# A change to a kernel

A Trainium2 kernel in Tile for eight cores. Each change is traced through the code before it is run; then its result is given, and at the end why.

## The inputs

From the reference program:

~~~python
D_MODEL = 1024
BATCH = 1
SEQ = 512
DEPTH = 1
HEAD_DIM = 64
DIL_GROUPS = ((128, 1), (512, 4), (2048, 16))
N_DIL_GROUPS = 3
HEADS_PER_GROUP = 8
DIL_WIDTH = N_DIL_GROUPS * HEADS_PER_GROUP * HEAD_DIM
DIL_OUT = HEADS_PER_GROUP * HEAD_DIM
DIFF_HEADS = D_MODEL // (2 * HEAD_DIM)
DIFF_QK = DIFF_HEADS * 2 * HEAD_DIM
DIFF_V = DIFF_HEADS * 2 * HEAD_DIM
BLK = 128
NUM_BUCKETS = 32
MAX_DISTANCE = 2048
N_BIAS_HEADS = N_DIL_GROUPS * HEADS_PER_GROUP + DIFF_HEADS
IN_WIDTH = 3 * DIL_WIDTH + 2 * DIFF_QK + DIFF_V + 2 * D_MODEL
PEER_HEADS = 8
PEER_DQ = 256
PEER_DK = PEER_DQ // 2
N_KEYS = 128
N_EXPERTS = N_KEYS * N_KEYS
PEER_TOPK = 16
PEER_CHUNK = 128
NORM_EPS = 1e-6
SUBLN_EPS = 1e-5
NEG_INF = -1e30
kernel_name = 'hybrid_dilated_diff_peer_block'
_drawn_inputs = setup_float32
def setup_float32(seed: int = 0) -> dict:
    key = jax.random.key(0)
    ks = jax.random.split(key, 21)
    f32 = jnp.float32
    def nrm(k, shape, std):
        return jax.random.normal(k, shape, f32) * std
    x = nrm(ks[0], (BATCH, SEQ, D_MODEL), 1.0)
    c = nrm(ks[1], (BATCH, D_MODEL), 1.0)
    w_ada = nrm(ks[2], (DEPTH, D_MODEL, 6 * D_MODEL), 0.5 * D_MODEL ** -0.5)
    b_ada = nrm(ks[3], (DEPTH, 6 * D_MODEL), 0.02)
    norm1_g = 1.0 + nrm(ks[4], (DEPTH, D_MODEL), 0.02)
    norm2_g = 1.0 + nrm(ks[5], (DEPTH, D_MODEL), 0.02)
    w_in = nrm(ks[6], (DEPTH, D_MODEL, IN_WIDTH), D_MODEL ** -0.5)
    w_proj_a = nrm(ks[7], (DEPTH, DIL_OUT, D_MODEL), DIL_OUT ** -0.5)
    w_proj_b = nrm(ks[8], (DEPTH, DIFF_V, D_MODEL), DIFF_V ** -0.5)
    w_out = nrm(ks[9], (DEPTH, D_MODEL, D_MODEL), D_MODEL ** -0.5)
    lam_q1 = nrm(ks[10], (DEPTH, HEAD_DIM), 0.1)
    lam_k1 = nrm(ks[11], (DEPTH, HEAD_DIM), 0.1)
    lam_q2 = nrm(ks[12], (DEPTH, HEAD_DIM), 0.1)
    lam_k2 = nrm(ks[13], (DEPTH, HEAD_DIM), 0.1)
    subln_g = 1.0 + nrm(ks[14], (DEPTH, 2 * HEAD_DIM), 0.02)
    rel_bias = nrm(ks[15], (NUM_BUCKETS, N_BIAS_HEADS), 0.5)
    peer_wq = nrm(ks[16], (DEPTH, D_MODEL, PEER_HEADS * PEER_DQ), D_MODEL ** -0.5)
    peer_subkeys = nrm(ks[17], (DEPTH, 2, N_KEYS, PEER_DK), PEER_DK ** -0.5)
    peer_u = nrm(ks[18], (DEPTH, N_EXPERTS, D_MODEL), D_MODEL ** -0.5)
    peer_v = nrm(ks[19], (DEPTH, N_EXPERTS, D_MODEL), PEER_HEADS ** -0.5)
    final_g = 1.0 + nrm(ks[20], (D_MODEL,), 0.02)
    return {'x': x, 'c': c, 'w_ada': w_ada, 'b_ada': b_ada, 'norm1_g': norm1_g, 'norm2_g': norm2_g,
            'w_in': w_in, 'w_proj_a': w_proj_a, 'w_proj_b': w_proj_b, 'w_out': w_out,
            'lam_q1': lam_q1, 'lam_k1': lam_k1, 'lam_q2': lam_q2, 'lam_k2': lam_k2, 'subln_g': subln_g,
            'rel_bias': rel_bias, 'peer_wq': peer_wq, 'peer_subkeys': peer_subkeys,
            'peer_u': peer_u, 'peer_v': peer_v, 'final_g': final_g}
def setup_float32(seed=0):
    import zlib
    import numpy as np
    out = dict(_drawn_inputs(seed))
    spreads = {}
    factors = {'b_ada': 3.475,
     'norm1_g': 8.0,
     'norm2_g': 23.494,
     'lam_q1': 200.0,
     'lam_q2': 41.864,
     'lam_k2': 22.992,
     'subln_g': 24.827,
     'final_g': 23.102}
    for name, (base, spread) in spreads.items():
        noise = np.random.default_rng([zlib.crc32(name.encode()), seed]).standard_normal(out[name].shape)
        drawn = base * np.exp(spread * noise) if base else spread * noise
        out[name] = __import__('jax').numpy.asarray(drawn.astype(out[name].dtype))
    for name, factor in factors.items():
        out[name] = (out[name] * factor).astype(out[name].dtype)
    return out
def setup_inputs():
    return {k: jnp.asarray(v).astype(jnp.bfloat16) for k, v in setup_float32(0).items()}
~~~

## The kernel

This version passes the check below. Parts that the changes do not touch are left out, as marked.

~~~python
import math
import ml_dtypes
import numpy as np
import concourse.bass as bass
from concourse import mybir
BF = mybir.dt.bfloat16
HF = mybir.dt.float16
F32 = mybir.dt.float32
U32 = mybir.dt.uint32
ACT = mybir.ActivationFunctionType
ALU = mybir.AluOpType
AX = mybir.AxisListType
GROUPS = [list(range(8))]
N_BUCKETS = 32
MASK_ROW = 32
def input_shard_spec():
    allc = ("core_a", "core_b", "hbm")
    return {
        "w_ada": (None, None, allc),
        "b_ada": (None, allc),
        "peer_u": (None, allc, None),
        "peer_v": (None, allc, None),
    }
def _bucket(dist):
    d = np.maximum(dist, 0)
    ratio = np.log(np.maximum(d, 1).astype(np.float32) / np.float32(16)).astype(np.float32) / np.float32(math.log(128.0))
    large = np.minimum(16 + (ratio * np.float32(16)).astype(np.int32), 31)
    return np.where(d < 16, d, large)
# ... lines 29 to 42 left out
def kernel(tc, ins, outs):
# ... lines 44 to 49 left out
    NB = oh_np.shape[1]
# ... lines 51 to 56 left out
    iota_dram = nc.inline_tensor(np.tile(np.arange(128, dtype=np.float32)[None], (128, 1)), name="iota128")
    scr = nc.dram_tensor("bias_scr", [4, NB], BF)
# ... lines 59 to 61 left out
    ):
        def ps(shape=(128, 512), dt=F32, tag="big"):
            return pp.tile(list(shape), dt, name=tag, tag=tag, bufs={"big": 3, "S": 2, "pt": 2, "o": 1}[tag])
        eyes = gp.tile([128, 384], BF, name="eyes")
        eyeh = gp.tile([128, 128], HF, name="eyeh")
        eyef = gp.tile([128, 128], F32, name="eyef")
        iot = gp.tile([128, 128], F32, name="iot")
        ones = gp.tile([128, 128], BF, name="ones")
        uT = gp.tile([128, 8, 2048], BF, name="uT", tag="uT")
        wsh = gp.tile([128, 8, 256], HF, name="wsh")
        wsl = gp.tile([128, 8, 256], BF, name="wsl")
        mod_all = gp.tile([128, 8, 6], F32, name="mod_all")
        x2T = gp.tile([128, 8, 64], F32, name="x2T")
        n2g = gp.tile([128, 8], BF, name="n2g")
        fg = gp.tile([128, 8], BF, name="fg")
        A2 = gp.tile([128, 8], F32, name="A2")
        skT = gp.tile([128, 2, 128], BF, name="skT")
        xhat = gp.tile([128, 2, 8, 4, 64], HF, name="xhat")
        mv = mod_all[:].rearrange("p r b -> p (r b)")
        sh1, sc1, g1, sh2, sc2, g2 = (mv[:, 8 * i:8 * i + 8] for i in range(6))
        ident = eyes[:, 0:128]
        perm_b = eyes[:, 128:256]
        flip = eyes[:, 256:384]
        with tc.sbuf_pool(name="ph1", bufs=1) as p1:
            csb = p1.tile([128, 8], BF, name="csb")
            nc.sync.dma_start(out=csb[:], in_=c[0].rearrange("(b p) -> p b", p=128))
            nc.gpsimd.dma_start(out=eyes[:], in_=eye_dram[:, :])
            xnat = p1.tile([128, 4, 1024], BF, name="xnat", tag="xnat")
            for n in range(4):
                (nc.scalar, nc.sync)[n % 2].dma_start(out=xnat[:, n], in_=x[0][128 * n:128 * n + 128, :])
            wada = p1.tile([128, 8, 768], BF, name="wada", tag="wo")
# ... lines 93 to 95 left out
            bada = p1.tile([128, 6], BF, name="bada")
            nc.gpsimd.dma_start(out=bada[:], in_=ins["b_ada"][0].rearrange("(b p) -> p b", p=128))
            n1g = p1.tile([128, 8], BF, name="n1g")
            nc.gpsimd.dma_start(out=n1g[:], in_=ins["norm1_g"][0].rearrange("(b p) -> p b", p=128))
            ohs = p1.tile([33, NB], BF, name="ohs")
            nc.gpsimd.dma_start(out=ohs[:], in_=oh_dram[:, :])
            relb = p1.tile([33, 4], BF, name="relb")
            relc = p1.tile([33, 4], BF, name="relc")
# ... lines 104 to 108 left out
            lamq = p1.tile([1, 4, 64], BF, name="lamq")
            for i, k in enumerate(("lam_q1", "lam_k1", "lam_q2", "lam_k2")):
                nc.gpsimd.dma_start(out=lamq[:, i], in_=ins[k][:, :])
            subg = p1.tile([128, 1], BF, name="subg")
            nc.gpsimd.dma_start(out=subg[:], in_=ins["subln_g"][0].rearrange("(p o) -> p o", o=1))
            wA = p1.tile([128, 8, 9, 64], BF, name="wA")
            wD = p1.tile([128, 8, 3, 128], BF, name="wD")
            wg = p1.tile([128, 8, 2, 128], BF, name="wg")
# ... lines 117 to 121 left out
            VE, AE = mybir.EngineType.DVE, mybir.EngineType.Activation
            with tc.manual_schedule(engines={VE, AE, mybir.EngineType.PE, mybir.EngineType.SP}):
                th = p1.tile([128, 8], F32, name="th")
                cond = p1.tile([128, 8], F32, name="cond")
                ch = p1.tile([128, 8, 2], BF, name="ch")
                ssq = p1.tile([128, 4], F32, name="ssq")
                rn = p1.tile([128, 4], F32, name="rn")
                mhalf = p1.tile([128, 4], F32, name="mhalf")
                permf = p1.tile([128, 128], F32, name="permf")
# ... lines 131 to 137 left out
                for n in range(4):
                    if n % 2:
                        junk = p1.tile([128, 1024], BF, name="junk", tag="t2", bufs=1)
                        nc.scalar.activation(junk[:], xnat[:, n, :], ACT.Square, accum_out=ssq[:, n:n + 1])
                    else:
                        junkv = p1.tile([128, 1024], BF, name="junkv", tag="t1", bufs=1)
# ... lines 144 to 146 left out
                nc.vector.tensor_copy(permf[:], perm_b)
                nc.vector.tensor_copy(eyef[:], ident)
                nc.vector.tensor_copy(eyeh[:], ident)
                rexp = p1.tile([128, 4, 128], F32, name="rexp", tag="t1", bufs=1)
                nc.vector.tensor_copy(rexp[:], rn[:].unsqueeze(2).to_broadcast([128, 4, 128]))
                pts = []
                def xpose(db):
                    pt = ps(tag=("S", "pt", "S", "pt", "big", "big", "S", "pt")[db])
                    for n in range(4):
                        nc.tensor.matmul(pt[:, 128 * n:128 * n + 128], lhsT=xnat[:, n, 128 * db:128 * db + 128], rhs=perm_b, start=True, stop=True)
                    pts.append(pt)
                for db in range(6):
                    xpose(db)
                prb = ps(tag="big")
# ... lines 161 to 166 left out
                xpose(6)
                xpose(7)
                modc = p1.tile([128, 6], F32, name="modc")
                xown = p1.tile([128, 8, 64], BF, name="xown")
                xr = p1.tile([128, 8, 512], F32, name="xr", tag="xr")
                rbc = p1.tile([128, 512], F32, name="rbc", tag="t3")
                nc.scalar.copy(rbc[:], prb[:])
                for db in range(8):
                    nc.scalar.copy(xown[:, db, :], pts[db][:, bass.ds(acp * 64, 64)])
                    nc.vector.tensor_tensor(xr[:, db, :], pts[db][:], rbc[:], op=ALU.mult)
                    if db == 0:
                        nc.vector.tensor_reduce(modc[:], pm[:], axis=AX.X, op=ALU.add)
                        nc.vector.tensor_tensor(modc[:], modc[:], bada[:], op=ALU.add)
                        nc.vector.tensor_copy(wA[0:1, 0, :, 0:1], modc[0:1, 0:1].unsqueeze(2).to_broadcast([1, 9, 1]))
                        nc.vector.tensor_copy(wD[0:1, 0, 1:3, 0:1], modc[0:1, 0:1].unsqueeze(2).to_broadcast([1, 2, 1]))
                with tc.collective(replica_groups=GROUPS, shared_outs=[mod_all[:]], sems=1) as cc:
                    cc.remote_dma_broadcast_einops(mod_all[:], modc[:], remote_sem=cc.sems[0], repeat="R p f -> S p R f")
                    cc.wait_inc(cc.sems[0], 16, acquire=[mod_all[:]])
                nc.vector.tensor_scalar(relc[:], relb[:], 8.0, None, op0=ALU.mult)
                bvec = p1.tile([4, NB], BF, name="bvec")
                for k in range(3):
                    w = min(512, NB - 512 * k)
                    pt = ps(tag="o")
                    nc.tensor.matmul(pt[0:4, 0:w], lhsT=relc[:], rhs=ohs[:, 512 * k:512 * k + w], start=True, stop=True)
                    nc.scalar.copy(bvec[:, 512 * k:512 * k + w], pt[0:4, 0:w])
                for e in range(1, 3):
                    nc.sync.dma_start(out=wD[:, :, e, :], in_=wDv[:, :, e, bass.ds(sp * 128, 128)])
                nc.sync.dma_start(out=scr[:, :], in_=bvec[:])
                for s_, e in enumerate((0, 1, 3, 4, 2, 5, 6, 7, 8)):
                    nc.sync.dma_start(out=wA[:, :, s_, :], in_=wAv[:, :, e, bass.ds(sp * 64, 64)])
                Td = p1.tile([128, 512], BF, name="Td")
                T0 = p1.tile([128, 256], BF, name="T0")
                T1 = p1.tile([128, 128], BF, name="T1")
                T2 = p1.tile([128, 128], BF, name="T2")
                nc.sync.dma_start(out=Td[:], in_=bass.AP(scr, 3 * NB, [[1, 128], [1, 512]]))
                nc.sync.dma_start(out=T0[:], in_=bass.AP(scr, 639, [[1, 128], [1, 256]]))
                nc.sync.dma_start(out=T1[:], in_=bass.AP(scr, NB + 1022, [[1, 32], [0, 4], [1, 128]]))
                nc.sync.dma_start(out=T2[:], in_=bass.AP(scr, 2 * NB + 1181, [[1, 32], [0, 4], [1, 128]]))
                for gi in range(2):
                    nc.sync.dma_start(out=wg[:, :, gi, :], in_=wgv[:, :, gi, bass.ds(sp * 128, 128)])
                nc.sync.dma_start(out=n2g[:], in_=ins["norm2_g"][0].rearrange("(b p) -> p b", p=128))
                nc.sync.dma_start(out=fg[:], in_=ins["final_g"].rearrange("(b p) -> p b", p=128))
                nc.sync.dma_start(out=iot[:], in_=iota_dram[:, :])
                sk = p1.tile([128, 2, 128], BF, name="sk")
                nc.sync.dma_start(out=sk[:], in_=ins["peer_subkeys"][0].rearrange("s k d -> k s d"))
                wqT = p1.tile([128, 2, 1024], BF, name="wqT")
                wpa = p1.tile([128, 4, 1024], BF, name="wpa", tag="xnat")
                wpb = p1.tile([128, 8, 1024], BF, name="wpb", tag="xr")
                wo = p1.tile([128, 8, 1024], BF, name="wo", tag="wo")
# ... lines 216 to 222 left out
                A1 = p1.tile([128, 8], F32, name="A1")
                nc.vector.scalar_tensor_tensor(A1[:], sc1, 1.0, n1g[:], op0=ALU.add, op1=ALU.mult)
                hh_ = p1.tile([128, 8, 512], HF, name="hh")
                hl_ = p1.tile([128, 8, 512], BF, name="hl")
                for db in range(8):
                    t = p1.tile([128, 512], F32, name="ht", tag="ht", bufs=2)
# ... lines 229 to 231 left out
                lprod = p1.tile([1, 2, 64], F32, name="lprod")
                lsum = p1.tile([1, 2], F32, name="lsum")
# ... lines 234 to 236 left out
                lneg = p1.tile([1, 1], F32, name="lneg")
                nc.vector.scalar_tensor_tensor(lneg[:], lsum[:, 1:2], -(0.8 - 0.6), lsum[:, 0:1], op0=ALU.add, op1=ALU.subtract)
                nlam = p1.tile([128, 1], F32, name="nlam")
                onef = p1.tile([1, 128], F32, name="onef")
                nc.vector.memset(onef[:], 1.0)
                pl = ps((128, 1), tag="pt")
                nc.tensor.matmul(pl[:], lhsT=onef[:], rhs=lneg[:], start=True, stop=True)
                nc.vector.tensor_copy(nlam[:], pl[:])
                sgs = p1.tile([128, 1], F32, name="sgs")
                nc.vector.tensor_scalar(sgs[:], subg[:], 1.0 - (0.8 - 0.6), None, op0=ALU.mult)
            def wblk(b, db):
                if b < 3:
                    return wA[:, db, 2 * b:2 * b + 2, :].rearrange("p e c -> p (e c)")
                return wD[:, db, b - 3, :]
            qah = p1.tile([64, 6, 512], HF, name="qah")
            qal = p1.tile([64, 6, 512], BF, name="qal")
            qdh = p1.tile([128, 2, 512], HF, name="qdh")
            qdl = p1.tile([128, 2, 512], BF, name="qdl")
            def proj(blocks):
                acc = {b: ps() for b in blocks}
                for db in range(8):
                    for b in blocks:
                        nc.tensor.matmul(acc[b][:], lhsT=wblk(b, db), rhs=hh_[:, db, :], start=(db == 0), stop=False)
                        nc.tensor.matmul(acc[b][:], lhsT=wblk(b, db), rhs=hl_[:, db, :], start=False, stop=(db == 7))
                for b in blocks:
                    if b < 3:
                        for u in range(2):
                            src = acc[b][64 * u:64 * u + 64, :]
                            nc.scalar.copy(qah[:, 2 * b + u, :], src)
                            nc.vector.tensor_tensor(qal[:, 2 * b + u, :], src, qah[:, 2 * b + u, :], op=ALU.subtract)
                    else:
                        nc.scalar.copy(qdh[:, b - 3, :], acc[b][:])
                        nc.vector.tensor_tensor(qdl[:, b - 3, :], acc[b][:], qdh[:, b - 3, :], op=ALU.subtract)
            vd = p1.tile([128, 4, 128], HF, name="vd")
            oas = p1.tile([64, 8, 64], HF, name="oas")
            oasv = oas[:].rearrange("p s t -> p (s t)")
            obs = p1.tile([128, 8, 64], HF, name="obs")
            obsv = obs[:].rearrange("p s t -> p (s t)")
            def dil_tile(n):
                wk = 32 * (n + 1)
                a0 = 0 if n else 128
                S = ps(tag="S")
                c1, c2 = 256, 256 + wk
                rows = slice(128 * n, 128 * n + 128)
                t0v = T0[:, a0:256].rearrange("p (j l m) -> p j m l", l=32, m=4)
                kr = slice(128 * n - 128 + a0, 128 * n + 128)
                prods = ((qah, qah), (qah, qal), (qal, qah))
                for i_, (qt, kt) in enumerate(prods):
                    nc.tensor.matmul(S[:, a0:256], lhsT=qt[:, 0, rows], rhs=kt[:, 2, kr], start=(i_ == 0), stop=False, skip_group_check=True)
                nc.tensor.matmul(S[:, a0:256], lhsT=flip, rhs=t0v, start=False, stop=True, skip_group_check=True)
                nc.tensor.matmul(S[:, c1:c1 + wk], lhsT=flip, rhs=T1[:, 96 - 32 * n:128], start=False, stop=False, skip_group_check=True)
                nc.tensor.matmul(S[:, c2:c2 + wk], lhsT=flip, rhs=T2[:, 96 - 32 * n:128], start=False, stop=False, skip_group_check=True)
                for (qi, ki, cc_) in ((1, 3, c1), (4, 5, c2)):
                    for (qt, kt) in prods:
                        for m in range(4):
                            mr = slice(128 * n + 32 * m, 128 * n + 32 * m + 32)
                            kk = kt[:, ki, :].rearrange("p (n m l) -> p n m l", n=4, m=4)[:, 0:n + 1, m, :]
                            nc.tensor.matmul(S[32 * m:32 * m + 32, cc_:cc_ + wk], lhsT=qt[:, qi, mr], rhs=kk, start=False, stop=True, skip_group_check=True, tile_position=(0, 32 * m))
                w = c2 + wk
                mx = p1.tile([128, 1], F32, name="mx", bufs=4)
                den = p1.tile([128, 1], F32, name="den", bufs=4)
                P = p1.tile([128, 512], HF, name="P", bufs=2)
                nc.vector.reduce_max(mx[:], S[:, a0:w], axis=AX.X)
                nc.vector.tensor_scalar(mx[:], mx[:], -0.125, None, op0=ALU.mult)
                nc.scalar.activation(P[:, a0:w], S[:, a0:w], ACT.Exp, bias=mx[:], scale=0.125, accum_out=den[:])
                nc.vector.reciprocal(den[:], den[:])
                nc.vector.tensor_scalar(P[:, a0:w], P[:, a0:w], den[:], None, op0=ALU.mult)
                pt = ps((128, 4, 128), HF, tag="pt")
                for j in range(0 if n else 1, 2):
                    nc.tensor.transpose(pt[:, j, :], P[:, 128 * j:128 * j + 128], eyeh[:])
                for j in range(2):
                    nc.tensor.transpose(pt[0:wk, 2 + j, :], P[:, c1 + wk * j:c1 + wk * j + wk], eyeh[:])
                PT = p1.tile([128, 4, 128], HF, name="PT", bufs=2)
                nc.vector.tensor_copy(PT[:, (0 if n else 1):2, :], pt[:, (0 if n else 1):2, :])
                nc.scalar.copy(PT[0:wk, 2:4, :], pt[0:wk, 2:4, :])
                oaT = ps((64, 128), tag="o")
                first = True
                for j in range(0 if n else 1, 2):
                    nc.tensor.matmul(oaT[:], lhsT=v0[:, n - 1 + j, :], rhs=PT[:, j, :], start=first, stop=False, skip_group_check=True)
                    first = False
                for j in range(2):
                    for m in range(4):
                        nc.tensor.matmul(oaT[:, 32 * m:32 * m + 32], lhsT=v12[0:wk, m, 64 * j:64 * j + 64], rhs=PT[0:wk, 2 + j, 32 * m:32 * m + 32], start=False, stop=(j == 1), skip_group_check=True)
                nc.scalar.copy(oasv[:, rows], oaT[:])
            def dif_tile(n):
                w = 128 * (n + 1)
                rows = slice(128 * n, 128 * n + 128)
                Ps, dens = [], []
                for t in range(2):
                    S = ps(tag="S")
                    pr = slice(64 * t, 64 * t + 64)
                    tdv = Td[:, 384 - 128 * n:512].rearrange("p (j l m) -> p j m l", l=32, m=4)
                    for i_, (qt, kt) in enumerate(((qdh, qdh), (qdh, qdl), (qdl, qdh))):
                        nc.tensor.matmul(S[:, 0:w], lhsT=qt[pr, 0, rows], rhs=kt[pr, 1, 0:w], start=(i_ == 0), stop=False, skip_group_check=True)
                    nc.tensor.matmul(S[:, 0:w], lhsT=flip, rhs=tdv, start=False, stop=True, skip_group_check=True)
                    mx = p1.tile([128, 1], F32, name="mx", bufs=4)
                    den = p1.tile([128, 1], F32, name="dend", bufs=4)
                    P = p1.tile([128, 512], F32, name="Pd", bufs=4)
                    nc.vector.reduce_max(mx[:], S[:, 0:w], axis=AX.X)
                    nc.vector.tensor_scalar(mx[:], mx[:], -0.125, None, op0=ALU.mult)
                    nc.scalar.activation(P[:, 0:w], S[:, 0:w], ACT.Exp, bias=mx[:], scale=0.125, accum_out=den[:])
                    nc.vector.reciprocal(den[:], den[:])
                    Ps.append(P)
                    dens.append(den)
                nc.vector.tensor_tensor(dens[1][:], dens[1][:], nlam[:], op=ALU.mult)
                nc.vector.tensor_scalar(Ps[0][:, 0:w], Ps[0][:, 0:w], dens[0][:], None, op0=ALU.mult)
                Wc = p1.tile([128, 512], BF, name="Wc", bufs=2)
                nc.vector.scalar_tensor_tensor(Wc[:, 0:w], Ps[1][:, 0:w], dens[1][:], Ps[0][:, 0:w], op0=ALU.mult, op1=ALU.add)
                pt = ps((128, 4, 128), BF, tag="pt")
                for j in range(n + 1):
                    nc.tensor.transpose(pt[:, j, :], Wc[:, 128 * j:128 * j + 128], ident)
                WT = p1.tile([128, 4, 128], BF, name="WT", bufs=2)
                nc.scalar.copy(WT[:, 0:n + 1, :], pt[:, 0:n + 1, :])
                ob = ps((128, 128), tag="o")
                for j in range(n + 1):
                    nc.tensor.matmul(ob[:], lhsT=WT[:, j, :], rhs=vd[:, j, :], start=(j == 0), stop=(j == n))
                so = p1.tile([128, 1], F32, name="so", bufs=2)
                jo = p1.tile([128, 128], BF, name="jo", bufs=2)
                nc.scalar.activation(jo[:], ob[:], ACT.Square, accum_out=so[:])
                nc.vector.tensor_scalar(so[:], so[:], 1.0 / 128, 1e-5, op0=ALU.mult, op1=ALU.add)
                nc.gpsimd.tensor_tensor(so[:], so[:], mhalf[:, 0:1], op=ALU.pow)
                on = p1.tile([128, 128], HF, name="on", bufs=2)
                nc.vector.tensor_scalar(on[:], ob[:], so[:], None, op0=ALU.mult)
                pt = ps((128, 128), HF, tag="pt")
                nc.tensor.transpose(pt[:], on[:], eyeh[:])
                nc.scalar.activation(obsv[:, rows], pt[:], ACT.Copy, scale=sgs[:])
            proj([3, 4])
            pv = ps((128, 4, 128))
            for n in range(4):
                for db in range(8):
                    nc.tensor.matmul(pv[:, n, :], lhsT=hh_[:, db, 128 * n:128 * n + 128], rhs=wD[:, db, 2, :], start=(db == 0), stop=(db == 7), skip_group_check=True)
            nc.scalar.copy(vd[:], pv[:])
            pt = ps((128, 2, 128), BF, tag="pt")
            for p_ in range(2):
                nc.tensor.transpose(pt[:, p_, :], sk[:, p_, :], ident)
            nc.vector.tensor_copy(skT[:], pt[:])
            for d2 in range(4):
                pw = ps((128, 2, 256))
                for b in range(2):
                    for p_ in range(2):
                        db = 2 * d2 + b
                        nc.tensor.matmul(pw[:, b, 128 * p_:128 * p_ + 128], lhsT=wqT[:, p_, 128 * db:128 * db + 128], rhs=skT[:, p_, :], start=True, stop=True, skip_group_check=True)
                nc.scalar.copy(wsh[:, 2 * d2:2 * d2 + 2, :], pw[:])
                nc.vector.tensor_tensor(wsl[:, 2 * d2:2 * d2 + 2, :], pw[:], wsh[:, 2 * d2:2 * d2 + 2, :], op=ALU.subtract)
# ... lines 381 to 384 left out
            proj([0, 1, 2])
            v0 = p1.tile([128, 4, 64], HF, name="v0")
            v12 = p1.tile([128, 4, 128], HF, name="v12")
# ... lines 388 to 395 left out
            v12T = p1.tile([128, 4, 4, 32], HF, name="v12T")
            nc.scalar.copy(v12T[:], pv[:].rearrange("p (n m l) -> p m n l", n=4, m=4))
            pvt = ps((128, 4, 128), HF, tag="pt")
            for m in range(4):
                nc.tensor.transpose(pvt[:, m, :], v12T[:, m].rearrange("p n l -> p (n l)"), eyeh[:])
            nc.vector.tensor_copy(v12[:], pvt[:])
            dil_tile(3)
# ... lines 403 to 405 left out
            tgs = p1.tile([128, 8, 2, 64], HF, name="tgs")
            for gi in range(2):
                pg = ps()
                for db in range(8):
                    nc.tensor.matmul(pg[:], lhsT=wg[:, db, gi, :], rhs=hh_[:, db, :], start=(db == 0), stop=(db == 7))
                nc.scalar.activation(tgs[:, :, gi, :], pg[:].rearrange("p (s t) -> p s t", s=8), ACT.Tanh, scale=0.5)
            oaR = p1.tile([64, 8, 64], HF, name="oaR")
            obR = p1.tile([128, 8, 64], HF, name="obR")
            tg = p1.tile([128, 8, 2, 64], HF, name="tg")
            with tc.collective(replica_groups=GROUPS, shared_outs=[oaR[:], tg[:]], sems=2) as cc:
                cc.remote_dma_broadcast_einops(oaR[:], oas[:], remote_sem=cc.sems[0], rearrange="R p S f -> S p R f")
                cc.remote_dma_broadcast_einops(tg[:].rearrange("p s g t -> p s (g t)"), tgs[:].rearrange("p s g t -> p s (g t)"), remote_sem=cc.sems[1], rearrange="R p S f -> S p R f")
                cc.wait_inc(cc.sems[0], 16, acquire=[oaR[:]])
                cc.wait_inc(cc.sems[1], 16, acquire=[tg[:]])
            with tc.collective(replica_groups=GROUPS, shared_outs=[obR[:]], sems=1) as cc:
                cc.remote_dma_broadcast_einops(obR[:], obs[:], remote_sem=cc.sems[0], rearrange="R p S f -> S p R f")
                cc.wait_inc(cc.sems[0], 16, acquire=[obR[:]])
            oaP = p1.tile([128, 4, 64], HF, name="oaP")
            oav = oaR[:].rearrange("p (k two) t -> p k two t", two=2)
            for i in range(2):
                nc.vector.tensor_copy(oaP[64 * i:64 * i + 64], oav[:, :, i, :])
            ma = p1.tile([128, 8, 64], F32, name="ma")
            mb = p1.tile([128, 8, 64], F32, name="mb")
            mg = p1.tile([128, 8, 64], HF, name="mg")
            pa = ps((128, 8, 64))
            for b in range(8):
                for k in range(4):
                    nc.tensor.matmul(pa[:, b, :], lhsT=wpa[:, k, 128 * b:128 * b + 128], rhs=oaP[:, k, :], start=(k == 0), stop=(k == 3))
            nc.vector.scalar_tensor_tensor(ma[:], tg[:, :, 0], 1.0, pa[:], op0=ALU.add, op1=ALU.mult)
            nc.vector.scalar_tensor_tensor(A2[:], sc2, 1.0, n2g[:], op0=ALU.add, op1=ALU.mult)
            g1h = p1.tile([128, 8], F32, name="g1h")
            nc.vector.tensor_scalar(g1h[:], g1, 0.5, None, op0=ALU.mult)
            for hf in range(2):
                sl = slice(4 * hf, 4 * hf + 4)
                pb_ = ps((128, 4, 64))
                for b in range(4):
                    for k in range(8):
                        nc.tensor.matmul(pb_[:, b, :], lhsT=wpb[:, k, 512 * hf + 128 * b:512 * hf + 128 * b + 128], rhs=obR[:, k, :], start=(k == 0), stop=(k == 7))
                nc.vector.scalar_tensor_tensor(mb[:, sl], tg[:, sl, 1], 1.0, pb_[:], op0=ALU.add, op1=ALU.mult)
                nc.vector.tensor_tensor(mg[:, sl], ma[:, sl], mb[:, sl], op=ALU.add)
            sq2 = p1.tile([128, 8, 64], BF, name="sq2")
            pn = ps((128, 64), tag="o")
            for hf in range(2):
                pmx = ps((128, 4, 64))
                for b in range(4):
# ... lines 451 to 458 left out
            r2 = p1.tile([128, 64], F32, name="r2")
            dum = p1.tile([128, 1], F32, name="dum")
# ... lines 461 to 465 left out
            xh = p1.tile([128, 8, 64], HF, name="xh")
            with tc.collective(replica_groups=GROUPS, shared_outs=[xhat[:, 0], xhat[:, 1]], sems=2) as cc:
# ... lines 468 to 471 left out
                for hf in range(2):
                    cc.wait_inc(cc.sems[hf], 16, acquire=[xhat[:, hf]])
        with tc.sbuf_pool(name="ph2", bufs=1) as p2:
            vt = p2.tile([128, 16, 1024], BF, name="vt")
# ... lines 476 to 478 left out
            iota_x = p2.tile([128, 128, 16], BF, name="iota_x")
            nc.gpsimd.tensor_copy(iota_x[:], iot[:].unsqueeze(2).to_broadcast([128, 128, 16]))
            iota_a = iota_x[:, 0:16, :]
            h2 = p2.tile([128, 8, 512], HF, name="h2")
            for db in range(8):
                xv2 = xhat[:, db // 4, :, db % 4, :].rearrange("p r (g t) -> p g r t", g=4)
                h2v = h2[:, db, :].rearrange("p (g r t) -> p g r t", g=4, r=8)
                if db % 2:
                    nc.scalar.activation(h2v, xv2, ACT.Identity, bias=sh2[:, db:db + 1], scale=A2[:, db:db + 1])
                else:
                    nc.vector.tensor_scalar(h2v, xv2, A2[:, db:db + 1], sh2[:, db:db + 1], op0=ALU.mult, op1=ALU.add)
            Lrs, Grs, Gss = [], [], []
            def topk_half(hf):
                Ls = p2.tile([48, 8, 32], BF, name="Ls", bufs=2)
                for g in range(2 * hf, 2 * hf + 2):
                    sc = ps((128, 2, 128), tag="S")
# ... lines 495 to 499 left out
                    tk = p2.tile([128, 2, 16], F32, name="tk", bufs=2)
                    ik = p2.tile([128, 2, 16], U32, name="ik", bufs=2)
                    ikf = p2.tile([128, 2, 16], F32, name="ikf", bufs=2)
                    for p_ in range(2):
                        rep = p2.tile([128, 128], F32, name="rep", bufs=2)
# ... lines 505 to 510 left out
                    cand = p2.tile([128, 16, 16], F32, name="cand", bufs=2)
                    nc.vector.tensor_tensor(cand[:], tk[:, 0, :].unsqueeze(2).to_broadcast([128, 16, 16]), tk[:, 1, :].unsqueeze(1).to_broadcast([128, 16, 16]), op=ALU.add)
                    cf = cand[:].rearrange("p a b -> p (a b)")
                    rep2 = p2.tile([128, 256], F32, name="rep2", bufs=2)
                    bs = p2.tile([128, 16], F32, name="bs", bufs=2)
                    bi = p2.tile([128, 16], U32, name="bi", bufs=2)
# ... lines 517 to 521 left out
                    ab = p2.tile([128, 2, 16], U32, name="ab", bufs=2)
                    abf = p2.tile([128, 2, 16], BF, name="abf", bufs=2)
# ... lines 524 to 526 left out
                    lst = p2.tile([128, 3, 16], F32, name="lst", bufs=2)
                    nm = p2.tile([128, 1], F32, name="nm", bufs=2)
                    z = p2.tile([128, 1], F32, name="z", bufs=2)
                    tn = p2.tile([128, 16], F32, name="tn", bufs=2)
                    om = p2.tile([128, 16], F32, name="om", bufs=2)
# ... lines 532 to 538 left out
                    eqs = p2.tile([128, 2, 16, 16], F32, name="eqs", bufs=1)
                    for p_ in range(2):
                        eq = p2.tile([128, 16, 16], BF, name="eq", bufs=4)
# ... lines 542 to 547 left out
                Lr = p2.tile([128, 3, 32], BF, name="Lr", bufs=2)
                with tc.collective(replica_groups=GROUPS, shared_outs=[Lr[:, i, :] for i in range(3)], sems=3) as cc:
                    for i in range(3):
                        cc.remote_dma_broadcast_einops(Lr[:, i, :], Ls[16 * i:16 * i + 16], remote_sem=cc.sems[i], rearrange="R k S t -> S (R k) t")
                    for i in range(3):
                        cc.wait_inc(cc.sems[i], 16, acquire=[Lr[:, i, :]])
                Lrs.append(Lr)
            def gates_half(hf):
                Lr = Lrs[hf]
                Gs = p2.tile([128, 8, 16, 32], BF, name="Gs", bufs=2)
                Gsv = Gs[:].rearrange("p s i t -> p (s i) t")
                for q in range(2):
                    O1 = p2.tile([128, 128, 16], BF, name="O1", bufs=2)
                    O2 = p2.tile([128, 128, 16], BF, name="O2", bufs=2)
# ... lines 562 to 566 left out
                        pgt = ps((128, 4, 128), tag="pt")
# ... lines 568 to 571 left out
                Gr = p2.tile([128, 8, 512], BF, name="Gr", bufs=2)
                with tc.collective(replica_groups=GROUPS, shared_outs=[Gr[:]], sems=1) as cc:
                    cc.remote_dma_broadcast_einops(Gr[:], Gs[:].rearrange("p s i t -> p s (i t)"), remote_sem=cc.sems[0], rearrange="R p S f -> S p R f")
                    cc.wait_inc(cc.sems[0], 16, acquire=[Gr[:]])
                Grs.append(Gr)
            act = [[p2.tile([128, 8, 4, 32], BF, name=f"act{h}{k}") for k in range(4)] for h in range(2)]
            def dense_act():
                for i in range(16):
                    pa_ = ps()
                    for db in range(8):
                        nc.tensor.matmul(pa_[:], lhsT=uT[:, db, 128 * i:128 * i + 128], rhs=h2[:, db, :], start=(db == 0), stop=(db == 7))
                    pav = pa_[:].rearrange("p (h g r t) -> p h r g t", h=2, g=2, r=8)
                    for hf in range(2):
                        nc.scalar.activation(act[hf][i // 4][:, :, i % 4, :].rearrange("p r (g t) -> p r g t", g=2), pav[:, hf], ACT.Gelu_apprx_tanh)
            Ors = []
            def out_half(hf):
# ... lines 588 to 590 left out
                Os = p2.tile([128, 8, 8, 32], BF, name="Os", bufs=2)
# ... lines 592 to 596 left out
                Or = p2.tile([128, 8, 256], BF, name="Or", bufs=2)
                with tc.collective(replica_groups=GROUPS, shared_outs=[Or[:]], sems=1) as cc:
                    cc.remote_dma_broadcast_einops(Or[:], Os[:].rearrange("p s b t -> p s (b t)"), remote_sem=cc.sems[0], rearrange="R p S f -> S p R f")
                    cc.wait_inc(cc.sems[0], 16, acquire=[Or[:]])
                Ors.append(Or)
            oalls = []
            def final_half(hf):
# ... lines 604 to 606 left out
                x3 = p2.tile([128, 8, 32], F32, name="x3", bufs=2)
                x3g = p2.tile([128, 8, 32], F32, name="x3g", bufs=2)
                nc.vector.tensor_tensor(x3[:], psm[:], g2.unsqueeze(2).to_broadcast([128, 8, 32]), op=ALU.mult)
                nc.vector.tensor_tensor(x3[:], x3[:], x2T[:, :, 32 * hf:32 * hf + 32], op=ALU.add)
                sq3 = p2.tile([128, 8, 32], BF, name="sq3", bufs=2)
                nc.scalar.activation(sq3[:], x3[:], ACT.Square)
                nc.vector.tensor_tensor(x3g[:], x3[:], fg[:].unsqueeze(2).to_broadcast([128, 8, 32]), op=ALU.mult)
                pn = ps((128, 32), tag="pt")
                for b in range(8):
                    nc.tensor.matmul(pn[:], lhsT=ones[:], rhs=sq3[:, b, :], start=(b == 0), stop=(b == 7))
                r3 = p2.tile([128, 32], F32, name="r3", bufs=2)
# ... lines 618 to 620 left out
                x3b = p2.tile([128, 8, 32], BF, name="x3b", bufs=2)
                nc.vector.tensor_tensor(x3b[:], x3g[:], r3[:].unsqueeze(1).to_broadcast([128, 8, 32]), op=ALU.mult)
                ot = p2.tile([32, 1024], BF, name="ot", bufs=2)
                for q in range(2):
                    pf = ps((32, 512), BF, tag="pt")
# ... lines 626 to 629 left out
                with tc.collective(replica_groups=GROUPS, shared_outs=[oall], sems=1) as cc:
                    cc.remote_dma_broadcast_einops(oall, ot[:], remote_sem=cc.sems[0], repeat="R p f -> S p R f")
                    cc.wait_inc(cc.sems[0], 16, acquire=[oall])
                ov = out[0].rearrange("(n l a m) d -> m l n a d", n=4, l=32, a=2, m=2)
                for a in range(2):
# ... lines 635 to 640 left out
            oall2 = gp.tile([32, 2, 8, 1024], BF, name="oall2", tag="uT")
# ... lines 642 to 645 left out
def eyes_ap(t):
    return t[:, :]
~~~

## The check

Each version is built for the chip and then run in the instruction-level simulator with its race detector on. The run must end, and the outputs must be finite and agree with the reference within bounds. A version can fail by a data race, a semaphore race, a deadlock, NaN or inf, wrong values, a read of memory that it has not written, or a refusal by the build. The simulator fills memory that was never written with NaN and refuses most reads of bytes that still belong to an earlier tile. Tile gives a tile its slot at its first write; tiles of one tag take their slots in the order in which the code first writes them, while other ready work may be reordered; a deadlock over slots is found when the kernel is built. The race detector takes semaphore waits and drains, with what follows from them, as order. Queue order serves between TensorE's matmuls and transposes, except in the row-tile case below; on another engine it does not order a compute instruction's write after an earlier compute instruction's read, whatever the distance. It also counts as data races, when nothing orders them, two engines on one PSUM bank and 32-partition quadrant, reads included; two matmuls from different row tiles of one tiling mode into one bank and quadrant; and two Pool instructions in which different Q7 cores both read or both write the same 16 partitions, the cores being counted from each operand's start partition. A wait on an engine's compute instruction covers its earlier compute instructions. Most reads of SBUF or PSUM bytes last written under another tensor's name are refused, padding included.

## Change 1, to the kernel above

~~~diff
--- before.py
+++ after.py
@@ -149,6 +149,7 @@
                 nc.vector.tensor_copy(eyeh[:], ident)
                 rexp = p1.tile([128, 4, 128], F32, name="rexp", tag="t1", bufs=1)
                 nc.vector.tensor_copy(rexp[:], rn[:].unsqueeze(2).to_broadcast([128, 4, 128]))
+                nc.vector.tensor_scalar(relc[:], relb[:], 8.0, None, op0=ALU.mult)
                 pts = []
                 def xpose(db):
                     pt = ps(tag=("S", "pt", "S", "pt", "big", "big", "S", "pt")[db])
@@ -164,13 +165,19 @@
                 for b in range(6):
                     for k in range(8):
                         nc.tensor.matmul(pm[:, b, :], lhsT=wada[:, k, 128 * b:128 * b + 128], rhs=ch[:, k, :], start=(k == 0), stop=(k == 7))
-                xpose(6)
-                xpose(7)
                 modc = p1.tile([128, 6], F32, name="modc")
                 xown = p1.tile([128, 8, 64], BF, name="xown")
                 xr = p1.tile([128, 8, 512], F32, name="xr", tag="xr")
                 rbc = p1.tile([128, 512], F32, name="rbc", tag="t3")
                 nc.scalar.copy(rbc[:], prb[:])
+                bvec = p1.tile([4, NB], BF, name="bvec")
+                for k in range(3):
+                    w = min(512, NB - 512 * k)
+                    pt = ps(tag="big")
+                    nc.tensor.matmul(pt[0:4, 0:w], lhsT=relc[:], rhs=ohs[:, 512 * k:512 * k + w], start=True, stop=True)
+                    nc.scalar.copy(bvec[:, 512 * k:512 * k + w], pt[0:4, 0:w])
+                xpose(6)
+                xpose(7)
                 for db in range(8):
                     nc.scalar.copy(xown[:, db, :], pts[db][:, bass.ds(acp * 64, 64)])
                     nc.vector.tensor_tensor(xr[:, db, :], pts[db][:], rbc[:], op=ALU.mult)
@@ -182,33 +189,27 @@
                 with tc.collective(replica_groups=GROUPS, shared_outs=[mod_all[:]], sems=1) as cc:
                     cc.remote_dma_broadcast_einops(mod_all[:], modc[:], remote_sem=cc.sems[0], repeat="R p f -> S p R f")
                     cc.wait_inc(cc.sems[0], 16, acquire=[mod_all[:]])
-                nc.vector.tensor_scalar(relc[:], relb[:], 8.0, None, op0=ALU.mult)
-                bvec = p1.tile([4, NB], BF, name="bvec")
-                for k in range(3):
-                    w = min(512, NB - 512 * k)
-                    pt = ps(tag="o")
-                    nc.tensor.matmul(pt[0:4, 0:w], lhsT=relc[:], rhs=ohs[:, 512 * k:512 * k + w], start=True, stop=True)
-                    nc.scalar.copy(bvec[:, 512 * k:512 * k + w], pt[0:4, 0:w])
+                nc.sync.dma_start(out=scr[:, :], in_=bvec[:])
                 for e in range(1, 3):
                     nc.sync.dma_start(out=wD[:, :, e, :], in_=wDv[:, :, e, bass.ds(sp * 128, 128)])
-                nc.sync.dma_start(out=scr[:, :], in_=bvec[:])
                 for s_, e in enumerate((0, 1, 3, 4, 2, 5, 6, 7, 8)):
                     nc.sync.dma_start(out=wA[:, :, s_, :], in_=wAv[:, :, e, bass.ds(sp * 64, 64)])
-                Td = p1.tile([128, 512], BF, name="Td")
-                T0 = p1.tile([128, 256], BF, name="T0")
-                T1 = p1.tile([128, 128], BF, name="T1")
-                T2 = p1.tile([128, 128], BF, name="T2")
-                nc.sync.dma_start(out=Td[:], in_=bass.AP(scr, 3 * NB, [[1, 128], [1, 512]]))
-                nc.sync.dma_start(out=T0[:], in_=bass.AP(scr, 639, [[1, 128], [1, 256]]))
-                nc.sync.dma_start(out=T1[:], in_=bass.AP(scr, NB + 1022, [[1, 32], [0, 4], [1, 128]]))
-                nc.sync.dma_start(out=T2[:], in_=bass.AP(scr, 2 * NB + 1181, [[1, 32], [0, 4], [1, 128]]))
+                    if s_ == 3:
+                        Td = p1.tile([128, 512], BF, name="Td")
+                        T0 = p1.tile([128, 256], BF, name="T0")
+                        T1 = p1.tile([128, 128], BF, name="T1")
+                        T2 = p1.tile([128, 128], BF, name="T2")
+                        nc.sync.dma_start(out=Td[:], in_=bass.AP(scr, 3 * NB, [[1, 128], [1, 512]]))
+                        nc.sync.dma_start(out=T0[:], in_=bass.AP(scr, 639, [[1, 128], [1, 256]]))
+                        nc.sync.dma_start(out=T1[:], in_=bass.AP(scr, NB + 1022, [[1, 32], [0, 4], [1, 128]]))
+                        nc.sync.dma_start(out=T2[:], in_=bass.AP(scr, 2 * NB + 1181, [[1, 32], [0, 4], [1, 128]]))
+                sk = p1.tile([128, 2, 128], BF, name="sk")
+                nc.sync.dma_start(out=sk[:], in_=ins["peer_subkeys"][0].rearrange("s k d -> k s d"))
                 for gi in range(2):
                     nc.sync.dma_start(out=wg[:, :, gi, :], in_=wgv[:, :, gi, bass.ds(sp * 128, 128)])
                 nc.sync.dma_start(out=n2g[:], in_=ins["norm2_g"][0].rearrange("(b p) -> p b", p=128))
                 nc.sync.dma_start(out=fg[:], in_=ins["final_g"].rearrange("(b p) -> p b", p=128))
                 nc.sync.dma_start(out=iot[:], in_=iota_dram[:, :])
-                sk = p1.tile([128, 2, 128], BF, name="sk")
-                nc.sync.dma_start(out=sk[:], in_=ins["peer_subkeys"][0].rearrange("s k d -> k s d"))
                 wqT = p1.tile([128, 2, 1024], BF, name="wqT")
                 wpa = p1.tile([128, 4, 1024], BF, name="wpa", tag="xnat")
                 wpb = p1.tile([128, 8, 1024], BF, name="wpb", tag="xr")
@@ -366,22 +367,16 @@
                 for db in range(8):
                     nc.tensor.matmul(pv[:, n, :], lhsT=hh_[:, db, 128 * n:128 * n + 128], rhs=wD[:, db, 2, :], start=(db == 0), stop=(db == 7), skip_group_check=True)
             nc.scalar.copy(vd[:], pv[:])
-            pt = ps((128, 2, 128), BF, tag="pt")
-            for p_ in range(2):
-                nc.tensor.transpose(pt[:, p_, :], sk[:, p_, :], ident)
-            nc.vector.tensor_copy(skT[:], pt[:])
-            for d2 in range(4):
-                pw = ps((128, 2, 256))
-                for b in range(2):
-                    for p_ in range(2):
-                        db = 2 * d2 + b
-                        nc.tensor.matmul(pw[:, b, 128 * p_:128 * p_ + 128], lhsT=wqT[:, p_, 128 * db:128 * db + 128], rhs=skT[:, p_, :], start=True, stop=True, skip_group_check=True)
-                nc.scalar.copy(wsh[:, 2 * d2:2 * d2 + 2, :], pw[:])
-                nc.vector.tensor_tensor(wsl[:, 2 * d2:2 * d2 + 2, :], pw[:], wsh[:, 2 * d2:2 * d2 + 2, :], op=ALU.subtract)
             dif_tile(3)
             dif_tile(2)
             dif_tile(1)
             dif_tile(0)
+            oaR = p1.tile([64, 8, 64], HF, name="oaR")
+            obR = p1.tile([128, 8, 64], HF, name="obR")
+            tg = p1.tile([128, 8, 2, 64], HF, name="tg")
+            with tc.collective(replica_groups=GROUPS, shared_outs=[obR[:]], sems=1) as cc:
+                cc.remote_dma_broadcast_einops(obR[:], obs[:], remote_sem=cc.sems[0], rearrange="R p S f -> S p R f")
+                cc.wait_inc(cc.sems[0], 16, acquire=[obR[:]])
             proj([0, 1, 2])
             v0 = p1.tile([128, 4, 64], HF, name="v0")
             v12 = p1.tile([128, 4, 128], HF, name="v12")
@@ -399,6 +394,18 @@
             for m in range(4):
                 nc.tensor.transpose(pvt[:, m, :], v12T[:, m].rearrange("p n l -> p (n l)"), eyeh[:])
             nc.vector.tensor_copy(v12[:], pvt[:])
+            pt = ps((128, 2, 128), BF, tag="pt")
+            for p_ in range(2):
+                nc.tensor.transpose(pt[:, p_, :], sk[:, p_, :], ident)
+            nc.vector.tensor_copy(skT[:], pt[:])
+            for d2 in range(4):
+                pw = ps((128, 2, 256))
+                for b in range(2):
+                    for p_ in range(2):
+                        db = 2 * d2 + b
+                        nc.tensor.matmul(pw[:, b, 128 * p_:128 * p_ + 128], lhsT=wqT[:, p_, 128 * db:128 * db + 128], rhs=skT[:, p_, :], start=True, stop=True, skip_group_check=True)
+                nc.scalar.copy(wsh[:, 2 * d2:2 * d2 + 2, :], pw[:])
+                nc.vector.tensor_tensor(wsl[:, 2 * d2:2 * d2 + 2, :], pw[:], wsh[:, 2 * d2:2 * d2 + 2, :], op=ALU.subtract)
             dil_tile(3)
             dil_tile(2)
             dil_tile(1)
@@ -409,32 +416,15 @@
                 for db in range(8):
                     nc.tensor.matmul(pg[:], lhsT=wg[:, db, gi, :], rhs=hh_[:, db, :], start=(db == 0), stop=(db == 7))
                 nc.scalar.activation(tgs[:, :, gi, :], pg[:].rearrange("p (s t) -> p s t", s=8), ACT.Tanh, scale=0.5)
-            oaR = p1.tile([64, 8, 64], HF, name="oaR")
-            obR = p1.tile([128, 8, 64], HF, name="obR")
-            tg = p1.tile([128, 8, 2, 64], HF, name="tg")
-            with tc.collective(replica_groups=GROUPS, shared_outs=[oaR[:], tg[:]], sems=2) as cc:
+            with tc.collective(replica_groups=GROUPS, shared_outs=[tg[:]], sems=1) as cc:
+                cc.remote_dma_broadcast_einops(tg[:].rearrange("p s g t -> p s (g t)"), tgs[:].rearrange("p s g t -> p s (g t)"), remote_sem=cc.sems[0], rearrange="R p S f -> S p R f")
+                cc.wait_inc(cc.sems[0], 16, acquire=[tg[:]])
+            with tc.collective(replica_groups=GROUPS, shared_outs=[oaR[:]], sems=1) as cc:
                 cc.remote_dma_broadcast_einops(oaR[:], oas[:], remote_sem=cc.sems[0], rearrange="R p S f -> S p R f")
-                cc.remote_dma_broadcast_einops(tg[:].rearrange("p s g t -> p s (g t)"), tgs[:].rearrange("p s g t -> p s (g t)"), remote_sem=cc.sems[1], rearrange="R p S f -> S p R f")
                 cc.wait_inc(cc.sems[0], 16, acquire=[oaR[:]])
-                cc.wait_inc(cc.sems[1], 16, acquire=[tg[:]])
-            with tc.collective(replica_groups=GROUPS, shared_outs=[obR[:]], sems=1) as cc:
-                cc.remote_dma_broadcast_einops(obR[:], obs[:], remote_sem=cc.sems[0], rearrange="R p S f -> S p R f")
-                cc.wait_inc(cc.sems[0], 16, acquire=[obR[:]])
-            oaP = p1.tile([128, 4, 64], HF, name="oaP")
-            oav = oaR[:].rearrange("p (k two) t -> p k two t", two=2)
-            for i in range(2):
-                nc.vector.tensor_copy(oaP[64 * i:64 * i + 64], oav[:, :, i, :])
-            ma = p1.tile([128, 8, 64], F32, name="ma")
-            mb = p1.tile([128, 8, 64], F32, name="mb")
+            ma = p1.tile([128, 8, 64], F32, name="ma", tag="t1")
+            mb = p1.tile([128, 8, 64], F32, name="mb", tag="t2")
             mg = p1.tile([128, 8, 64], HF, name="mg")
-            pa = ps((128, 8, 64))
-            for b in range(8):
-                for k in range(4):
-                    nc.tensor.matmul(pa[:, b, :], lhsT=wpa[:, k, 128 * b:128 * b + 128], rhs=oaP[:, k, :], start=(k == 0), stop=(k == 3))
-            nc.vector.scalar_tensor_tensor(ma[:], tg[:, :, 0], 1.0, pa[:], op0=ALU.add, op1=ALU.mult)
-            nc.vector.scalar_tensor_tensor(A2[:], sc2, 1.0, n2g[:], op0=ALU.add, op1=ALU.mult)
-            g1h = p1.tile([128, 8], F32, name="g1h")
-            nc.vector.tensor_scalar(g1h[:], g1, 0.5, None, op0=ALU.mult)
             for hf in range(2):
                 sl = slice(4 * hf, 4 * hf + 4)
                 pb_ = ps((128, 4, 64))
@@ -442,6 +432,20 @@
                     for k in range(8):
                         nc.tensor.matmul(pb_[:, b, :], lhsT=wpb[:, k, 512 * hf + 128 * b:512 * hf + 128 * b + 128], rhs=obR[:, k, :], start=(k == 0), stop=(k == 7))
                 nc.vector.scalar_tensor_tensor(mb[:, sl], tg[:, sl, 1], 1.0, pb_[:], op0=ALU.add, op1=ALU.mult)
+            nc.vector.scalar_tensor_tensor(A2[:], sc2, 1.0, n2g[:], op0=ALU.add, op1=ALU.mult)
+            g1h = p1.tile([128, 8], F32, name="g1h")
+            nc.vector.tensor_scalar(g1h[:], g1, 0.5, None, op0=ALU.mult)
+            oaP = p1.tile([128, 4, 64], HF, name="oaP")
+            oav = oaR[:].rearrange("p (k two) t -> p k two t", two=2)
+            for i in range(2):
+                nc.vector.tensor_copy(oaP[64 * i:64 * i + 64], oav[:, :, i, :])
+            for hf in range(2):
+                sl = slice(4 * hf, 4 * hf + 4)
+                pa = ps((128, 4, 64))
+                for b in range(4):
+                    for k in range(4):
+                        nc.tensor.matmul(pa[:, b, :], lhsT=wpa[:, k, 512 * hf + 128 * b:512 * hf + 128 * b + 128], rhs=oaP[:, k, :], start=(k == 0), stop=(k == 3))
+                nc.vector.scalar_tensor_tensor(ma[:, sl], tg[:, sl, 0], 1.0, pa[:], op0=ALU.add, op1=ALU.mult)
                 nc.vector.tensor_tensor(mg[:, sl], ma[:, sl], mb[:, sl], op=ALU.add)
             sq2 = p1.tile([128, 8, 64], BF, name="sq2")
             pn = ps((128, 64), tag="o")
@@ -483,7 +487,7 @@
             for db in range(8):
                 xv2 = xhat[:, db // 4, :, db % 4, :].rearrange("p r (g t) -> p g r t", g=4)
                 h2v = h2[:, db, :].rearrange("p (g r t) -> p g r t", g=4, r=8)
-                if db % 2:
+                if db in (2, 5):
                     nc.scalar.activation(h2v, xv2, ACT.Identity, bias=sh2[:, db:db + 1], scale=A2[:, db:db + 1])
                 else:
                     nc.vector.tensor_scalar(h2v, xv2, A2[:, db:db + 1], sh2[:, db:db + 1], op0=ALU.mult, op1=ALU.add)
~~~

### Trace

1. Hunks in order.
- Hunk 1: the `relc` multiply moves up on VectorE, after the `rexp` copy. It touches `relc` and `relb`, both [33,4].
- Hunk 2: three `bvec` matmuls and copies move ahead of `xpose(6)`, `xpose(7)`, and their PSUM tag goes from "o" (1 slot) to "big" (3 slots).
- Hunk 3: the old `bvec` block is removed. The `scr` store goes first on the SP queue, the four Toeplitz loads move inside the `wA` loop at `s_ == 3`, and the `sk` load moves up.
- Hunk 4: the `skT`/`pw` block is removed from before `dif_tile(3)`. `oaR`, `obR`, `tg` are created after `dif_tile(0)`, with the `obR` collective there.
- Hunk 5: the `skT`/`pw` block reappears after `v12`, before `dil_tile(3)`.
- Hunk 6: the two-semaphore collective becomes two with one semaphore each. `ma` takes tag "t1" and `mb` tag "t2".
- Hunk 7: the `pb_` loop comes before `oaP` and `pa`, and `pa` is split into two [128,4,64] halves.
- Hunk 8: ScalarE makes `h2` for `db in (2, 5)`, VectorE for the others.

2. `relc`. The write is `nc.vector.tensor_scalar(relc[:], relb[:], 8.0, None, op0=ALU.mult)`. `relb` is filled in lines 104 to 108, which are left out but lie before both positions. The first reader is `lhsT=relc[:]`, later in the code than the write. Does VectorE wait on something that needs VectorE? It waits only for whatever fills `relb`, and the printed lines place that ahead of the whole scheduled block. No cycle arises.

3. "big" slots under the fixed engine order. The tag list `("S", "pt", "S", "pt", "big", "big", "S", "pt")` puts `xpose(4)` and `xpose(5)` in two slots, and `prb = ps(tag="big")` takes the third. Those first two are read only in the `for db in range(8)` loop, at db 4 and 5, after the new `bvec` block. So `pt` for k=0 needs the slot of `prb`.
- ScalarE order: `nc.scalar.copy(rbc[:], prb[:])`, three `bvec` copies, then `xown`.
- TensorE order: the `prb` and `pm` matmuls, three `bvec` matmuls, `xpose(6)`, `xpose(7)`.
- Trip k=0: the matmul waits for the `rbc` copy, which waits only for the `prb` matmul.
- Trip k=1: it waits for the k=0 copy, which waits for the k=0 matmul. Trip k=2 is alike.

The slot comes from the set of free ones, so the two held slots do not block it. The chain runs forward.

4. Does `pm` hold a "big" slot too? Its creation is in lines 161 to 166, left out. `pm` is read by `tensor_reduce(modc[:], pm[:], ...)` at db 0, after the `bvec` block. Were `pm` in "big", no slot would be free for k=0 until that reduce has run. The old `bvec` used "o", created after that reduce, which is compatible with `pm` in "o" but does not prove it. The printed lines show no such holder, so this remains a residual doubt.

5. `xpose(6)` is the third "S" tile and needs the slot of `pts[0]`, released after db 0's `xown` copy and `xr` multiply. `xpose(7)` needs the slot of `pts[1]`, released after db 1. Does db 0 need anything from TensorE behind `xpose(6)`? It needs `rbc`, `pts[0]`, on VectorE `pm`, and, through the `bvec` copies ahead of its `xown` copy on ScalarE, the three `bvec` matmuls, all ahead on TensorE. Db 1 needs nothing behind `xpose(7)`. The reads at db 6 and 7 come later. This closes.

6. `bvec` shapes. With w = min(512, NB - 512k), `pt[0:4, 0:w]` fits a 2 KiB bank as fp32. The last `T2` index is 2·NB + 1181 + 31 + 127 = 2·NB + 1339, inside 4·NB. The three writes cover all NB columns before the `scr` store.

7. The SP queue. `scr[:, :]` is now stored first, waiting for the three ScalarE copies. None of those waits for an SP transfer behind it: `relb` and `ohs` come earlier, `ohs` from the GpSimd queue. The `wD` loads still follow the write `wD[0:1, 0, 1:3, 0:1]` by VectorE, which is traced in db 0.

The four loads at `s_ == 3` come after four `wA` loads instead of nine. Could they read `scr` before it lands? The Trainium skill's DMA page says two DMAs are unordered even on one engine, so only the completion wait serves. The store still precedes the loads in the trace on the same tensor `scr`, so the tracked dependency gives that wait whatever the number of transfers between. The `if` body runs once, and `Td` to `T2` are all defined before use. `sk` is only earlier.

8. `skT` and `wsh` after `v12`. `sk` and `wqT` are loaded earlier. The "pt" tile is written after `pvt`, whose only reader is the `v12` copy. The four `pw` tiles take "big" after `pv`, with readers `wsh` and `wsl` immediately following. Each `pw` quarter is a complete start/stop product, so clearing bits in the bank harms no open sum. The printed code between the old and new places reads none of `skT`, `wsh`, `wsl`; lines 388 to 395 are left out. The use as `wsh` is in the top-k part, partly left out and later.

9. The `obR` collective. It sends `obs`. `dif_tile(3)` to `dif_tile(0)` write rows 384–511 down to 0–127 of `obsv`, so all 512 columns are written before the send. `dil_tile` writes `oasv`, another tile, so no later write hits a buffer being sent. `obR` is a fresh untagged tile with no earlier writer. One semaphore, one broadcast, one wait of 16 on `cc.sems[0]`: no other increment is addressed to it.

10. The `tg` and `oaR` split. `tg` waits on its own `cc.sems[0]` and `oaR` on its own collective's `cc.sems[0]`. Could an `oaR` arrival satisfy the `tg` wait? Each collective requests `sems=1` and names its own, and each has one 16-count broadcast as before. Every core traces the order `obR`, `tg`, `oaR`, so no core waits in a different order from its peers. `tgs` is complete after gi 0 and 1, `oas` after `dil_tile(0)`.

11. Crossing with transposing loads. Lines 216 to 222, which fill `wqT` and the others, are left out, so whether they transpose in flight is not visible. Tile orders transposes against remote sends, and those loads are traced before the moved collective. This cannot form a backward wait from the printed lines.

12. Tags "t1" and "t2". `junkv` is 1024·2 = 2048 B and `rexp` 4·128·4 = 2048 B in "t1"; `ma` is 8·64·4 = 2048 B. `junk` is 2048 B in "t2" and `mb` 2048 B. `rexp`'s visible purpose ends with the early products, and no printed reader of `rexp` or `junk` follows. Does `ma` hold stale bytes? The two halves write `ma[:, 0:4]` and `ma[:, 4:8]`, and each is read only in the `mg` add of the same half. `mb` is fully written in the preceding loop. Space falls by 4 KiB.

13. The `pa` split. For hf=0, b 0 to 3 use `wpa` columns 0–511; for hf=1, `512 * hf + 128 * b` gives 512–1023. The old b = 4·hf + b, so the values agree. Slots: pb0, pb1, pa0, pa1 on three "big" slots. pa1 needs pb0's, released by the `mb` operation, which waits on `tg` only. `oaP` is filled in both 64-partition halves before the first `pa` matmul. Each VectorE operation has one PSUM input. `A2` and `g1h` still precede the pmx loop and phase two.

14. `h2`. Both branches compute A2·x + sh2, with [128,1] fp32 scalars. The set {2,5} and its complement cover all eight db. Legal on both engines.

15. Weighing. No printed line yields a fault certain on any schedule. The riskiest new access is the `bvec` matmul into "big" while two transposed tiles hold slots; `nc.scalar.copy(rbc[:], prb[:])`, placed before it, frees the third. The remaining doubt is `pm`'s unseen tag, which could show as a slot deadlock in the build. The forecast is a pass.

Verdict before the run: it passes the check (chance of passing: 78 in 100).

### Result

The version passed the check.

## Why change 1 passed

A near version deadlocked:

~~~text
concourse.bass_interp.DeadlockException: Deadlock detected!
Tile S_270 (needed by I-271, InstMatmult from kernel.py::157) is waiting for a slot of tag 'S' (without tag= or offset=, a tile's tag is its name) of pool 'ps' (bufs=2); all of that tag's slots are held by S_186, S_196.
If the tiles on a line above must be live at the same time, raise bufs= for their tag or give some of them another tag.
Core 0, ins I-272, InstMatmult from kernel.py::157 deadlocked waiting for instruction I-271, InstMatmult from kernel.py::157 to start in instruction I-272
[cut]
~~~

From that version to this one:

~~~diff
--- before.py
+++ after.py
@@ -166,6 +166,4 @@
                     for k in range(8):
                         nc.tensor.matmul(pm[:, b, :], lhsT=wada[:, k, 128 * b:128 * b + 128], rhs=ch[:, k, :], start=(k == 0), stop=(k == 7))
-                xpose(6)
-                xpose(7)
                 modc = p1.tile([128, 6], F32, name="modc")
                 xown = p1.tile([128, 8, 64], BF, name="xown")
@@ -179,4 +177,6 @@
                     nc.tensor.matmul(pt[0:4, 0:w], lhsT=relc[:], rhs=ohs[:, 512 * k:512 * k + w], start=True, stop=True)
                     nc.scalar.copy(bvec[:, 512 * k:512 * k + w], pt[0:4, 0:w])
+                xpose(6)
+                xpose(7)
                 for db in range(8):
                     nc.scalar.copy(xown[:, db, :], pts[db][:, bass.ds(acp * 64, 64)])
~~~

The place most easily broken is the order of TensorE work around `xpose(6)` and `xpose(7)`, inside `tc.manual_schedule(engines={VE, AE, mybir.EngineType.PE, mybir.EngineType.SP})`, where the written order of those engines stands.

Tag "S" has 2 slots, taken by `xpose(0)` and `xpose(2)`. `xpose(6)` needs one back, and it comes only after the `xown` copy and `xr` multiply of db 0. That ScalarE copy stands behind the three `bvec` copies, each of which needs a `bvec` matmul.

In the near version `xpose(6)` preceded those matmuls on TensorE. The matmul of `xpose(6)` waited for the db 0 readers, of which the ScalarE copy waited behind the `bvec` copies, and the `bvec` copies waited for matmuls queued behind `xpose(6)`. The message names the first link: `S_270` waits for a slot of tag 'S' held by `S_186`, `S_196`. The rest of the cycle is cut from it and is read from the code.

Here the `bvec` loop precedes `xpose(6)`, so every chain runs forward. In the kernel before the change the calls stood at the early place too, but the `bvec` copies came after the db loop. The rule is the message's slot wait together with the code's fixed order.

The trace in hindsight. Step 5 decided it: it asked whether db 0 needs anything from TensorE behind `xpose(6)` and found nothing. Step 3 supplied the forward chain of `prb`, the `rbc` copy and the three `bvec` matmuls.

Step 12 is right where it says "Space falls by 4 KiB". `ma` and `mb` are 2048 B each and now take the slots of tags "t1" and "t2", which does give 4 KiB for those two; the remaining tiles keep their sizes, so the figure stands. Step 13 is false where it says that the `mb` operation "waits on `tg` only": it also reads `pb_[:]`, whose matmuls read `obR`. Those matmuls stand ahead of the `pa` matmuls, so the slot chain still runs forward.

Step 4 left open the tag of `pm`, whose creation is left out; the pass settles that no slot deadlock follows from it. Steps 2, 8 and 11 also touched left-out lines. The build's acceptance settles the slots as built, nothing about the chip.

To carry over. When work is moved between a tile's request and the release of its slot under a fixed engine order, check that no engine's queue puts the waiting instruction ahead of one that the releasing reader needs.
